# A change to a kernel

A Trainium2 kernel in raw Bass. Each change is traced through the code before it is run; then its result is given, and at the end why.

## The inputs

From the reference program:

~~~python
D_MODEL = 1024
BATCH = 1
SEQ = 256
DEPTH = 2
HEAD_DIM = 64
N_Q_HEADS = 8
N_KV_HEADS = 2
GQA_GROUP = N_Q_HEADS // N_KV_HEADS
ATTN_WIDTH = N_Q_HEADS * HEAD_DIM
KV_WIDTH = N_KV_HEADS * HEAD_DIM
N_CONV_GROUPS = 8
CONV_WIDTH = N_CONV_GROUPS * HEAD_DIM
MIX_WIDTH = ATTN_WIDTH + CONV_WIDTH
CONV_K = 3
WINDOW = 128
BLOCK = 128
D_FF = 2816
NORM_EPS = 1e-6
Q_END = ATTN_WIDTH
K_END = Q_END + KV_WIDTH
V_END = K_END + KV_WIDTH
CB_END = V_END + CONV_WIDTH
CC_END = CB_END + CONV_WIDTH
CH_END = CC_END + CONV_WIDTH
IN_WIDTH = CH_END
DEPTH_2 = 1
N_META = 16
GRID_W = 64
EPS = 1e-6
MLA_HEADS = 8
MLA_NOPE = 128
MLA_ROPE = 64
MLA_V = 128
MLA_Q_RANK = 256
MLA_KV_RANK = 256
MLA_WIDTH = MLA_HEADS * MLA_V
ROPE_BASE = 10000.0
Q_BLOCK = 128
NA_HEADS = 16
NA_HEAD_DIM = 64
NA_WIDTH = NA_HEADS * NA_HEAD_DIM
NA_WIN_R = 8
NA_WIN_C = 16
D_INNER = MLA_WIDTH + NA_WIDTH
IN_SIZES = (MLA_Q_RANK, MLA_KV_RANK, MLA_ROPE, MLA_WIDTH, NA_WIDTH, NA_WIDTH, NA_WIDTH, NA_WIDTH)
def setup_inputs(seed=0):
    out = dict(first_inputs(seed))
    for name, value in second_inputs(seed + 1).items():
        if name != "x":
            out[name + "_2"] = value
    return out
def setup_inputs(seed=0):
    import zlib
    import numpy as np
    out = dict(_drawn_inputs(seed))
    spreads = {}
    factors = {'attn_sink': 4.513,
     'norm_w_2': 6.012,
     'q_lat_norm_w_2': 8.0,
     'kv_lat_norm_w_2': 8.0,
     'mla_qn_w_2': 8.0,
     'mla_qpe_w_2': 8.0,
     'mla_kn_w_2': 8.0,
     'mla_kpe_w_2': 8.0,
     'na_q_norm_w_2': 8.0,
     'na_k_norm_w_2': 8.0,
     'na_meta_bias_2': 3.65}
    for name, (base, spread) in spreads.items():
        noise = np.random.default_rng([zlib.crc32(name.encode()), seed]).standard_normal(out[name].shape)
        drawn = base * np.exp(spread * noise) if base else spread * noise
        out[name] = jnp.asarray(drawn.astype(out[name].dtype))
    for name, factor in factors.items():
        out[name] = (out[name] * factor).astype(out[name].dtype)
    return out
~~~

## The kernel

This version passes the check below. Parts that the changes do not touch are left out, as marked.

~~~python
from contextlib import ExitStack
import numpy as np
import concourse.bass as bass
from concourse import mybir
F32 = mybir.dt.float32
F32R = mybir.dt.float32r
ACT = mybir.ActivationFunctionType
ALU = mybir.AluOpType
AX_X = mybir.AxisListType.X
P = 128
D = 1024
KT = D // P
T = 256
META = 16
TM = T + META
LAYERS = 2
FF = 2816
FT = FF // P
EPS = 1e-6
MASKED = -1e30
HEADS, HD, BLK = 8, 64, 128
QT = HEADS * HD // P
CT = 4
MH, MN, MR = 8, 128, 64
NH = 16
GW, WR, WC = 64, 4, 16
QC, KC = 32, 40
HS = TM + 48
KW = KC * WR
# ... lines 30 to 33 left out
SLOTS = 4
# ... lines 35 to 46 left out
        self.pieces, self.start, self.before, self.w8, self.cols = pieces, start, before, w8, cols
# ... lines 48 to 51 left out
def plan_layer():
    phases, before, w8 = {}, [0] * SLOTS, 0
    for name, pieces, start, cols in (
        ("gu1", GU, 0, PT8), ("dn1", DN, 0, PTD), ("qkv", QKV, 0, PT8), ("conv", CONV, 0, PT8),
        ("wout", WOUT, CONV % SLOTS, PT8), ("gu2", GU, 0, PT8), ("dn2", DN, 0, PTD),
    ):
        phases[name] = Phase(pieces, start, list(before), w8, cols)
        before = [b + u for b, u in zip(before, slot_uses(pieces, start))]
        if cols == PT8:
# ... lines 61 to 86 left out
CONV_ORDER = [(0, 0), (0, 1), (0, 2), (1, 0), (1, 1), (1, 2), (2, 0), (2, 1), (3, 0), (3, 1), (2, 2), (3, 2)]
MIX_ORDER = [0, QT, 1, QT + 1, 2, 3, QT + 2, QT + 3]
# ... lines 89 to 94 left out
TOKENS = {"kv": TM, "kpe": TM, "ql": T, "kn": TM, "qn": T, "qpe": T, "naq": T, "nak": TM, "gate": T}
# ... lines 96 to 101 left out
def build(nc, xT, metaT, w8, wd, small, mats, btab, rope, colmask, metabias, relbias, out):
    with ExitStack() as ctx:
        def sem(name):
            return ctx.enter_context(nc.semaphore(name))
        def sb(name, shape, dt=F32, stack=ctx):
            return stack.enter_context(nc.sbuf_tensor(name, shape, dt))
# ... lines 108 to 122 left out
        pr_all = sb("probs", [P, 4 * TM])
        PT = sb("probs_T", [P, 4, 3 * BLK])
        S, Pr = (a[:, 0:6 * BLK].rearrange("p (s c) -> p s c", s=2) for a in (s_all, pr_all))
        S4, Pr4 = (a[:].rearrange("p (s c) -> p s c", s=4) for a in (s_all, pr_all))
        Sn = s_all[:, 0:4 * NW].rearrange("p (s c) -> p s c", s=4)
        Prn = pr_all[:, 0:8 * BLK].rearrange("p (s c) -> p s c", s=4)
# ... lines 129 to 135 left out
        nm = sb("neg_max", [P, 2 * NH])
# ... lines 137 to 139 left out
        rec = sb("reciprocals", [P, 2 * NH])
        vmask = sb("meta_rows", [P, 1])
        fin = sb("final_gains", [P, 2 * KT])
        ident, ones64, rot = mat[:, 0, :], mat[:, 1, :], mat[:, 2, :]
        with ExitStack() as first:
            sb("g_hi_phase", [P, 48], F32, first)
            ghi = sb("g_hi", [P, FT, T], F32R, first)
            glo = sb("g_lo", [P, FT, T], F32R, first)
            bt = sb("btab_sb", [P, HEADS, 3 * BLK], F32, first)
            q32 = sb("q_32", [P, QT, T], F32, first)
            k32 = sb("k_32", [P, T], F32, first)
            v32 = sb("v_32", [P, 2, P], F32, first)
            cc32 = sb("conv_c", [P, T], F32, first)
            u = sb("conv_u", [P, T + 2], F32, first)
            ya = sb("conv_ya", [P, 2, T], F32, first)
            yb = sb("conv_yb", [P, T], F32, first)
            yc = sb("conv_yc", [P, T], F32, first)
            m32 = sb("mix_32", [P, 2, T], F32, first)
            neg_sink = sb("neg_sink", [P, QT, 2], F32, first)
        with ExitStack() as second:
            sb("y_hi_phase", [P, 48], F32, second)
            yhi = sb("y_hi", [P, 16 * T], F32R, second)
            ylo = sb("y_lo", [P, 16 * T], F32R, second)
            k_all = sb("k_heads", [P, 8 * NK], F32, second)
            kn = k_all[:, 0:8 * TM].rearrange("p (h c) -> p h c", h=8)
            kna = k_all[:].rearrange("p (h c) -> p h c", h=8)
            qn = sb("q_heads", [P, 8, T], F32, second)
            qp = sb("q_rope", [P, MH // 2, T], F32, second)
            V = sb("v_heads", [P, 3, D], F32, second)
# ... lines 169 to 179 left out
        KEYS = (0, BLK, TM - BLK)
        latw = {"kv": (0, TM, HS), "ql": (QL0, T, T)}
        bank = [ctx.enter_context(nc.psum_tensor(f"bank{i}", [P, 512], F32)) for i in range(8)]
        SCORE, SCORES, TRANS, OUT, SUM, XSUM = 4, (4, 5), (6, 7), 1, 7, 6
# ... lines 184 to 186 left out
        w_used = [sem(f"w_used{s}") for s in range(SLOTS)]
# ... lines 188 to 209 left out
        sc_done, nm_done, sink_set = sem("sc_done"), sem("nm_done"), sem("sink_set")
        exp_done, den_done, rec_done = sem("exp_done"), sem("den_done"), sem("rec_done")
        tr_done, pt_done, pv_done = sem("tr_done"), sem("pt_done"), sem("pv_done")
        pn_done = sem("pn_done")
# ... lines 214 to 239 left out
        STEPS0 = LAYERS * QT
        NA0 = U0 + 2 * MH
        PAIRS = NH // 2
        def wait_output(eng, outs, n):
            piece = outs[n][2]
            if ends_piece(outs, n):
                eng.wait_ge(w_used[piece % SLOTS], uses2(piece))
# ... lines 247 to 250 left out
        def conv_bank(jj, kind):
            return bank[2 if (jj, kind) == (CT - 2, 2) else (2, 3, 0)[kind]][:, 0:T]
        def score_bank(step, hh, mla):
            at = step % 2 * NW
            return bank[2 * (step % 2) + hh][:, 0:TM] if mla else bank[hh][:, at:at + NW]
        def key_window(b):
            return slice(0, NW) if b == 0 else slice(NK - NW, NK)
        def probs_window(v):
            at = 0 if v % 4 < 2 else NK - NW - EDGE
            return Prn[:, v % 4, at:at + NW]
        def value_tiles(b):
            return ((0, EDGE, 0), (1, P, EDGE)) if b == 0 else ((1, P, 0), (2, EDGE, P))
        C_LOADS = 16 * 6
        def first_square(k):
            return (s_all, pr_all)[k // 4][:, k % 4 * T:(k % 4 + 1) * T]
        @block.sync
        def _(sp):
            for s in raw_full:
                sp.sem_inc(s, 16 * PRIME)
            def load_x(p):
                half = slice(p * KT // 2, (p + 1) * KT // 2)
                sp.dma_start(x[:, half, 0:T], xT[:, half]).then_inc(x_loaded[p], 16)
            def load(src, cols, slot, count):
                sp.wait_ge(lo_ready[slot], count - 1)
                sp.dma_start(raw[:, slot, 0:cols], src).then_inc(raw_full[slot], 16)
            def load_phase(name, l, ffn=None):
                ph = PHASES[name]
                def piece(i, j):
                    src = w8[l * W8_LAYER + (ph.w8 + i) + j * SLOTS] if ffn is None else \
                        wd[l * (2 * DN) + (ffn * DN + i) + j * SLOTS]
                    load(src, ph.cols, ph.slot(i), uses(name, i, l, j))
                if name == "conv":
                    for i, (jj, kind) in enumerate(CONV_ORDER):
                        load(w8[l * W8_LAYER + (ph.w8 + 3 * jj + kind)], ph.cols, ph.slot(i), uses(name, i, l))
                    return
                first = l == 0 and name == "gu1"
                if first:
# ... lines 288 to 292 left out
                with sp.Fori(int(first), ph.pieces // SLOTS) as j:
# ... lines 294 to 330 left out
        def _(pool):
# ... lines 332 to 343 left out
            def add_squares(q, weighted=False):
                for k in range(KT - 1):
                    pool.wait_ge(sq_done[k % 2], q * 4 + k // 2 + 1)
                    if weighted:
# ... lines 348 to 350 left out
                        pool.tensor_scalar(dst, sq[:, k % 2, 0:T], w6[:, k:k + 1], None, ALU.mult).then_inc(wsq_step, 1)
# ... lines 352 to 360 left out
            def final_gains():
                pool.tensor_tensor(g67, sml[:, 6 * KT:7 * KT], sml[:, 7 * KT:8 * KT], ALU.mult)
                pool.tensor_tensor(w6, sml[:, 6 * KT:7 * KT], sml[:, 6 * KT:7 * KT], ALU.mult).then_inc(fin_set, 1)
# ... lines 364 to 366 left out
            def meta_squares():
                pool.wait_ge(c_loaded, C_LOADS)
                pool.tensor_tensor(msq, xm, xm, ALU.mult).then_inc(msq_step, 1)
# ... lines 370 to 390 left out
            for l in range(LAYERS):
# ... lines 392 to 394 left out
                for jj in range(CT):
# ... lines 396 to 401 left out
                    for n, at in enumerate((yj, yb[:], yc[:])):
                        pool.tensor_scalar(at, u[:, 2 - n:T + 2 - n], tap[2 - n], None, ALU.mult).then_inc(y_step, 1)
# ... lines 404 to 408 left out
                    pool.tensor_tensor(yj, yj, rs[:, 0, 0:T], ALU.mult).then_inc(y_step, 1)
# ... lines 410 to 420 left out
            for step in range(NH):
# ... lines 422 to 430 left out
                for hh in range(2):
                    mask = cmask[:, b].unsqueeze(2).broadcast_to([P, KC, WR])
                    ins = pool.tensor_tensor(rel[:, s0 + hh, at:at + KW].rearrange("p (k r) -> p k r", r=WR),
                                             grid[:, hh, k0:k0 + KC], mask, ALU.add)
                    ins.then_inc(rel_ready, 1)
        @block.scalar
        def _(act):
# ... lines 438 to 440 left out
            def split(slot, cols, count, at=0):
                act.wait_ge(raw_full[slot], count * 16)
                act.wait_ge(w_used[slot], count - 1)
                act.activation(whi[:, slot, at:at + cols], raw[:, slot, 0:cols], ACT.Copy).then_inc(hi_ready[slot], 1)
            def split_ahead(name, nxt, l, i, j=0, last=True):
                ph, t = PHASES[name], i + LEAD
                if last and t >= ph.pieces:
                    n, t = PHASES[nxt], t - ph.pieces
                    split(n.slot(t), n.cols, uses(nxt, t, l + 1 if nxt == "gu1" else l), tile_at(nxt, t))
                else:
                    split(ph.slot(t), ph.cols, uses(name, t, l, j))
            def square(p, src):
                act.activation(sq[:, p, 0:src.shape[-1]], src, ACT.Square).then_inc(sq_done[p], 1)
            def rstd(total, slot, width, n, count):
                act.activation(lnv[:, slot, 0:n], total, ACT.Ln, scale=1.0 / width, bias=EPS).then_inc(ln_done, 1)
                act.wait_ge(ln_done, count)
                act.activation(rs[:, slot, 0:n], lnv[:, slot, 0:n], ACT.Exp, scale=-0.5).then_inc(rstd_done, 1)
            def final_norm():
# ... lines 459 to 461 left out
                act.activation(lnv[:, 0, 0:T], bank[SUM][:, 0:T], ACT.Ln, scale=1.0 / D, bias=EPS * EPS)\
                   .then_inc(ln_done, 1)
                act.wait_ge(ln_done, 7)
                act.activation(rs[:, 0, 0:T], lnv[:, 0, 0:T], ACT.Exp, scale=-0.5).then_inc(rstd_done, 1)
# ... lines 466 to 468 left out
                act.activation(lnv[:, 0, 0:T], bank[XSUM][:, 0:T], ACT.Ln, scale=1.0 / D, bias=EPS)\
                   .then_inc(ln_done, 1)
                act.wait_ge(ln_done, 8)
                act.activation(rs6, lnv[:, 0, 0:T], ACT.Exp, scale=-0.5).then_inc(rstd_done, 1)
# ... lines 473 to 516 left out
            def qkv(l):
                for i in range(LEAD):
                    split_ahead("qkv", "conv", l, i)
                for i in range(QKV - LEAD, QKV):
                    split_ahead("qkv", "conv", l, i)
            def exp_first(l, p):
                for hh in range(2):
                    u = 2 * p + hh
                    act.wait_ge(nm_done, l * HEADS + u + 1)
                    act.activation(Pr[:, hh, 0:BLK], S[:, hh, 0:BLK], ACT.Exp, bias=nm[:, 2 * u:2 * u + 1],
                                   scale=-1.0, accum_out=sums[:, 2 * u:2 * u + 1])
                    act.activation(Pr[:, hh, BLK:3 * BLK], S[:, hh, BLK:3 * BLK], ACT.Exp,
                                   bias=nm[:, 2 * u + 1:2 * u + 2], scale=-1.0, accum_out=sums[:, 2 * u + 1:2 * u + 2])
                    sink = sml[:, bass.ds(l * HEADS + (G_SINK + hh * QT + p), 1)]
                    act.activation(es[:, 2 * u:2 * u + 2], nm[:, 2 * u:2 * u + 2], ACT.Exp, bias=sink)\
                       .then_inc(exp_done, 1)
            def pt_first(l, p):
                for hh in range(2):
                    u = 2 * p + hh
                    act.wait_ge(tr_done, l * HEADS + u + 1)
                    act.activation(PT[:, u % 4], bank[TRANS[hh]][:, 0:3 * BLK], ACT.Copy).then_inc(pt_done, 1)
# ... lines 538 to 540 left out
            def mix_high(l, jj):
                act.wait_ge(m_done, l * CT + jj + (1 + PRIME))
                act.activation(ghi[:, 4 + jj, :], m32[:, jj % 2], ACT.Copy).then_inc(mix_hi, 1)
            def conv(l):
                for i in range(CONV):
                    q, odd = divmod(i, 2)
                    if i == 2:
                        act.wait_ge(vt_done, l + 1)
                        act.activation(lnv[:, 0, T:TM], bank[OUT][:, T:TM], ACT.Ln, scale=1.0 / D, bias=EPS)\
                           .then_inc(ms_ln, 1)
                        act.activation(v32[:].rearrange("p t c -> p (t c)"), bank[OUT][:, 0:T], ACT.Copy)\
                           .then_inc(v_done, 1)
                        act.wait_ge(ms_ln, l + 1)
# ... lines 554 to 564 stand in the diff
                mix_high(l, CT - 1)
            def wout(l, q):
                for o in range(KT):
                    if o < KT - 1:
                        split_ahead("wout", "gu2", l, o)
# ... lines 570 to 582 left out
            def high_half(slot, half):
# ... lines 584 to 586 left out
                ins = act.activation(whi[:, slot, to + at:to + at + PT8 // 2], raw[:, slot, at:at + PT8 // 2], ACT.Copy)
                ins.then_inc(half_hi if half == 0 else hi_ready[slot], 1)
# ... lines 589 to 678 left out
            def mla_attention():
                for i in range(MH + 3):
# ... lines 681 to 685 left out
                    if 1 <= i <= MH:
                        for hh in range(2):
                            v = unit(0, i - 1, hh)
                            act.wait_ge(tr_done, U0 + v + 1)
                            act.activation(PT[:, v % 4], bank[4 + hh][:, 0:3 * BLK], ACT.Copy).then_inc(pt_done, 1)
# ... lines 691 to 694 left out
            def pair_gate(m):
                if m < 8:
                    act.wait_ge(w_used[(FILL0 + m) % SLOTS], uses2(FILL0 + m))
# ... lines 698 to 726 left out
        def _(dve):
            for s in (*lo_ready, *gate_scaled, *up_scaled, *g_mul, *x_ready, cc_done, u_done, m_done):
                dve.sem_inc(s, PRIME)
            def split(slot, cols, count, at=0):
                dve.wait_ge(hi_ready[slot], count)
                dve.tensor_tensor(wlo[:, slot, at:at + cols], raw[:, slot, 0:cols],
                                  whi[:, slot, at:at + cols].bitcast(F32), ALU.subtract).then_inc(lo_ready[slot], 1)
# ... lines 734 to 748 left out
            def final_norm():
# ... lines 750 to 753 left out
                for k in range(KT + 1):
                    if k < KT:
                        dve.scalar_tensor_tensor(out=h32[:, k % 4, 0:T], in0=x[:, k, 0:T], scalar=g67[:, k:k + 1],
                                                 in1=rs[:, 0, 0:T], op0=ALU.mult, op1=ALU.mult).then_inc(h32_done, 1)
                    if k > 0:
                        low(7, k - 1, (k - 1) % 4)
            def final_x(k):
                if k == 0:
                    dve.wait_ge(rstd_done, 8)
                dve.scalar_tensor_tensor(out=x[:, k, 0:T], in0=x[:, k, 0:T], scalar=sml[:, 6 * KT + k:6 * KT + k + 1],
                                         in1=rs6, op0=ALU.mult, op1=ALU.mult).then_inc(fx_done, 1)
            def gate_up(name, nxt, l, w, q, ahead):
                n11 = l * (2 * HALF) + w * HALF
                def lap(j, last, done=0):
                    for r in range(SLOTS):
# ... lines 769 to 771 left out
                        dve.wait_ge(w_used[r], uses(name, i, l, j))
                        if r % 2 == 0:
                            if p == 0:
                                dve.wait_ge(rstd_done, q + 1)
                            dve.tensor_tensor(sq[:, p, 0:T], bank[2 * p][:, 0:T], rs[:, 0, 0:T], ALU.mult)\
# ... lines 777 to 779 left out
                        else:
                            dve.tensor_tensor(g32[:, p], bank[2 * p + 1][:, 0:T], rs[:, 0, 0:T], ALU.mult)\
# ... lines 782 to 784 left out
                            dve.tensor_tensor(g32[:, p], g32[:, p], sg[:, p], ALU.mult).then_inc(g_mul[p], 1)
# ... lines 786 to 796 left out
            def down(name, nxt, l, q):
                def lap(j, last):
                    for r in range(SLOTS):
                        i = r if not last else DN - SLOTS + r
                        split_ahead(name, nxt, l, i, j, last)
                        if r % 2:
                            p, o2 = r // 2, j if not last else KT // 2 - 1
                            dve.wait_ge(w_used[r], uses(name, i, l, j))
                            xo = x[:, o2 * 2 + p, 0:T]
                            dve.scalar_tensor_tensor(out=xo, in0=bank[4 + p][:, 0:T], scalar=0.5, in1=xo,
                                                     op0=ALU.mult, op1=ALU.add).then_inc(x_ready[p], 1)
# ... lines 808 to 813 left out
            def qkv(l):
                rstd = rs[:, 0, 0:T]
                dst = [q32[:, j, :] for j in range(QT)] + [k32[:], m32[:, 0, :]]
                dve.wait_ge(rstd_done, l * 3 + 2)
                for i in range(QKV):
                    dve.wait_ge(w_used[PHASES["qkv"].slot(i)], uses("qkv", i, l))
                    if i == QT:
                        dve.scalar_tensor_tensor(out=dst[i], in0=bank[i % 4][:, 0:T], scalar=HD ** -0.5, in1=rstd,
                                                 op0=ALU.mult, op1=ALU.mult).then_inc(qkv_done, 1)
                    else:
                        dve.tensor_tensor(dst[i], bank[i % 4][:, 0:T], rstd, ALU.mult).then_inc(qkv_done, 1)
# ... lines 825 to 831 left out
                dve.tensor_tensor(rs[:, 1, 0:T], rstd, rstd, ALU.mult).then_inc(rs2_done, 1)
            def negate_sinks(l, p):
                for hh in range(2):
                    at = G_SINK + p // QT * HEADS + hh * QT + p % QT
                    ins = dve.tensor_scalar(neg_sink[:, p % QT, hh:hh + 1], sml[:, bass.ds(l * HEADS + at, 1)], -1.0, None,
                                            ALU.mult)
                ins.then_inc(sink_set, 1)
            def neg_max_first(l, p):
                dve.wait_ge(sink_set, l * QT + p + 1)
                dve.wait_ge(sc_done, l * HEADS + 2 * p + 2)
                negate_sinks(l, p + 1)
                for hh in range(2):
                    u, h = 2 * p + hh, hh * QT + p
                    for b, cols in enumerate((slice(0, BLK), slice(BLK, 3 * BLK))):
                        ins = dve.tensor_tensor_reduce(S[:, hh, cols], bank[SCORES[hh]][:, cols], bt[:, h, cols],
                                                       -1.0, neg_sink[:, p, hh:hh + 1], ALU.add, ALU.min,
                                                       nm[:, 2 * u + b:2 * u + b + 1])
                    ins.then_inc(nm_done, 1)
            def normalise_first(l, p):
                c = 4 * p
                dve.wait_ge(exp_done, l * HEADS + 2 * p + 2)
                dve.tensor_tensor(den[:, c:c + 4], sums[:, c:c + 4], es[:, c:c + 4], ALU.add).then_inc(den_done, 1)
                dve.wait_ge(den_done, l * QT + p + 1)
                dve.reciprocal(rec[:, c:c + 4], den[:, c:c + 4]).then_inc(rec_done, 1)
                dve.wait_ge(rec_done, l * QT + p + 1)
                for hh in range(2):
                    for b, cols in enumerate((slice(0, BLK), slice(BLK, 3 * BLK))):
                        at = c + 2 * hh + b
                        ins = dve.tensor_scalar(Pr[:, hh, cols], Pr[:, hh, cols], rec[:, at:at + 1], None, ALU.mult)
                    ins.then_inc(pn_done, 1)
            def mix_low(l, n, src):
                k = MIX_ORDER[n]
                dve.wait_ge(mix_hi, l * 8 + n + 1)
                dve.tensor_tensor(glo[:, k, :], src, ghi[:, k, :].bitcast(F32), ALU.subtract).then_inc(mix_lo, 1)
            def gated(l, jj):
                i = CONV_ORDER.index((jj, 2))
                dve.wait_ge(w_used[PHASES["conv"].slot(i)], uses("conv", i, l))
                dve.wait_ge(y_step, (l * CT + jj) * 6 + (6 + PRIME))
                dve.tensor_tensor(m32[:, jj % 2], conv_bank(jj, 2), ya[:, jj % 2], ALU.mult).then_inc(m_done, 1)
            def conv(l):
                dve.wait_ge(b_loaded, 16)
                dve.wait_ge(const_set, 2)
                for i in range(CONV):
                    jj, kind = CONV_ORDER[i]
                    c = l * CT + jj
                    slot, count = PHASES["conv"].slot(i), uses("conv", i, l)
                    q, odd = divmod(i, 2)
                    if not odd and q < QT:
                        neg_max_first(l, q)
                    if not odd and 2 <= q < QT + 2:
                        mix_low(l, MIX_ORDER.index(q - 2), bank[OUT][:, 0:T])
                    if odd or q >= QT:
# ... lines 884 to 886 left out
                    if kind == 0:
                        dve.wait_ge(w_used[slot], count)
                        dve.wait_ge(rs2_done, l + 1)
                        dve.wait_ge(u_done, c + PRIME)
                        dve.tensor_tensor(cc32[:], bank[2][:, 0:T], rs[:, 1, 0:T], ALU.mult).then_inc(cc_done, 1)
                    if kind == 1:
                        dve.wait_ge(w_used[slot], count)
                        dve.wait_ge(cc_done, c + (1 + PRIME))
                        dve.wait_ge(y_step, c * 6 + (PRIME if jj == 0 else PRIME - 3))
                        dve.tensor_tensor(u[:, 2:T + 2], bank[3][:, 0:T], cc32[:], ALU.mult).then_inc(u_done, 1)
                    if not odd and q < QT:
                        normalise_first(l, q)
                    if i >= 2 and CONV_ORDER[i - 2][1] == 2:
                        jm = CONV_ORDER[i - 2][0]
                        mix_low(l, MIX_ORDER.index(QT + jm), m32[:, jm % 2])
                    if not odd and q < QT:
                        split_ahead("conv", "wout", l, i)
                mix_low(l, MIX_ORDER.index(QT + CT - 2), m32[:, (CT - 2) % 2])
                gated(l, CT - 1)
                mix_low(l, MIX_ORDER.index(QT + CT - 1), m32[:, (CT - 1) % 2])
            def wout(l, q):
                for o in range(KT):
                    dve.wait_ge(w_used[PHASES["wout"].slot(o)], uses("wout", o, l))
# ... lines 910 to 919 left out
            for hh in range(2):
                at = G_SINK + hh * QT
                ins = dve.tensor_scalar(neg_sink[:, 0, hh:hh + 1], sml[:, at:at + 1], -1.0, None, ALU.mult)
            ins.then_inc(sink_set, 1)
            def first_low(k):
                h = slice(k * HS, k * HS + T)
                dve.wait_ge(h_hi, k + 1)
                dve.scalar_tensor_tensor(out=hlo[:, h], in0=x[:, k, 0:T], scalar=sml[:, k:k + 1],
                                         in1=hhi[:, h].bitcast(F32), op0=ALU.mult, op1=ALU.subtract).then_inc(h_lo, 1)
            def low_half(slot, half):
# ... lines 930 to 935 left out
                ins = dve.tensor_tensor(wlo[:, slot, w], raw[:, slot, at:at + PT8 // 2], whi[:, slot, w].bitcast(F32),
                                        ALU.subtract)
                ins.then_inc(half_lo if half == 0 else lo_ready[slot], 1)
# ... lines 939 to 971 left out
            dve.reduce_sum(vmask[:], ident[:, P - META:P], AX_X).then_inc(second_set, 1)
# ... lines 973 to 983 left out
            def silu(count, j, gate, taken):
                dve.wait_ge(th_done, count + 1)
                dve.scalar_tensor_tensor(out=sgate[:, j], in0=sg[:, count % 2], scalar=1.0, in1=gate,
                                         op0=ALU.add, op1=ALU.mult).then_inc(taken, 1)
            def y_product(y, o):
# ... lines 989 to 994 left out
                dve.scalar_tensor_tensor(out=dst, in0=o, scalar=0.5, in1=gate,
                                         op0=ALU.mult, op1=ALU.mult).then_inc(y_done, 1)
# ... lines 997 to 1000 left out
            def projections(outs, st):
                for n in range(len(outs) + LAG + 3):
# ... lines 1003 to 1005 left out
                    if i in st["ropes"]:
# ... lines 1007 to 1015 left out
                        dve.tensor_tensor(dst, Pr[:, 0, 0:nt], Pr[:, 1, 0:nt], ALU.add).then_inc(rope_done, 1)
# ... lines 1017 to 1029 left out
                    if g is not None:
                        dve.wait_ge(rstd_done, 8 + g + 1)
                        for i in st["groups"][g]:
# ... lines 1033 to 1052 left out
                            for dst, src, rstd in parts:
                                ins = dve.scalar_tensor_tensor(
                                    out=dst, in0=src, scalar=sml[:, gain:gain + 1],
                                    in1=rstd, op0=ALU.mult, op1=ALU.mult)
                            ins.then_inc(pj_taken, 1)
# ... lines 1058 to 1082 left out
            def normalise(v, probs):
                c = v % 32
                dve.wait_ge(exp_done, U0 + v + 2)
                dve.reciprocal(rec[:, c:c + 2], sums[:, c:c + 2]).then_inc(rec_done, 1)
                dve.wait_ge(rec_done, STEPS0 + v // 2 + 1)
                for hh in range(2):
                    pr = probs(v + hh)
                    dve.tensor_scalar(pr, pr, rec[:, c + hh:c + hh + 1], None, ALU.mult).then_inc(pn_done, 1)
# ... lines 1091 to 1112 left out
            def pair_neg_max(p):
                for t in range(2):
                    for hh in range(2):
# ... lines 1116 to 1120 left out
                        dve.tensor_tensor_reduce(Sn[:, i % 4], score_bank(t, hh, False), rel[:, i % 4], -1.0, 3.0e38,
                                                 ALU.add, ALU.min, nm[:, c:c + 1]).then_inc(nm_done, 1)
            def taken(m):
# ... lines 1124 to 1126 left out
                else:
                    dve.wait_ge(w_used[piece % SLOTS], uses2(piece))
# ... lines 1129 to 1154 left out
            for o in range(8):
                piece = FILL0 + FILL + o
                split2(piece + LEAD)
                dve.wait_ge(w_used[piece % SLOTS], uses2(piece))
# ... lines 1159 to 1162 left out
        def _(pe):
            for s in w_used:
                pe.sem_inc(s, PRIME)
            def product(o, slot, t, xh, xl, first, last, n=P, at=0):
                h, lo = (w[:, slot, at + t * P:at + (t + 1) * P] for w in (whi, wlo))
                pe.matmul(o, h, xh, start=first, stop=False)
                pe.matmul(o, h, xl, start=False, stop=False)
                return pe.matmul(o, lo, xh, start=False, stop=last)
            def hcols(k, n=T):
                return hhi[:, k * HS:k * HS + n], hlo[:, k * HS:k * HS + n]
            def tile8(o, slot, n=T, at=0):
                for k in range(KT):
                    mm = product(o, slot, k, *hcols(k, n), k == 0, k == KT - 1, at=at)
                mm.then_inc(w_used[slot], 1)
            def first_pair(name, ready, q):
                for k in (*range(KT - 1), KT - 1):
                    for o in (1, 0) if k == KT - 1 else (0,):
# ... lines 1180 to 1182 left out
                        mm = product(bank[o][:, 0:T], o, k, *hcols(k), k == 0, k == KT - 1, at=tile_at(name, o))
                        if k == KT - 1:
                            mm.then_inc(w_used[o], 1)
                    if k == KT - 2:
                        ready(1)
                        sum_norm(q)
                        for k1 in range(KT - 1):
                            product(bank[1][:, 0:T], 1, k1, *hcols(k1), k1 == 0, False, at=tile_at(name, 1))
# ... lines 1191 to 1208 left out
            def sum_squares(p, count, first, last, n, total, lhs):
                pe.wait_ge(sq_done[p], count)
                pe.matmul(bank[total][:, 0:n], lhs, sq[:, p, 0:n], start=first, stop=last)\
                  .then_inc(sq_used[p], 1)
            def gate_up(name, l, w, q):
# ... lines 1214 to 1217 left out
                if q == 0:
                    for r in range(2):
                        for k in range(KT):
# ... lines 1221 to 1226 left out
                            mm = product(bank[r][:, 0:T], r, k, *hcols(k), k == 0, k == KT - 1, at=tile_at(name, r))
                        mm.then_inc(w_used[r], 1)
                else:
                    first_pair(name, lambda r: ready(r, 0), q)
                for r in range(2, SLOTS):
# ... lines 1232 to 1234 left out
                    tile8(bank[r][:, 0:T], r, at=tile_at(name, r))
                with pe.Fori(1, GU // SLOTS) as j:
                    for r in range(SLOTS):
                        ready(r, j)
                        tile8(bank[r][:, 0:T], r)
            def down(name, l, w, q):
                n11 = l * (2 * HALF) + w * HALF
                def lap(j):
                    for r in range(SLOTS):
# ... lines 1244 to 1249 left out
                        for k in range(HALF):
                            f = half * HALF + k
                            mm = product(bank[4 + p][:, 0:T], r, k, ghi[:, f, :], glo[:, f, :], f == 0, f == FT - 1)
                        mm.then_inc(w_used[r], 1)
                with pe.Fori(0, DN // SLOTS) as j:
                    lap(j)
            def qkv(l, q):
                first_pair("qkv", lambda i: pe.wait_ge(lo_ready[PHASES["qkv"].slot(i)], uses("qkv", i, l)), q)
                for i in range(2, QKV):
# ... lines 1259 to 1262 left out
                    tile8(bank[i % 4][:, 0:T], slot)
            def scores_first(l, p):
# ... lines 1265 to 1268 left out
                for q, k in ((slice(0, BLK), slice(0, BLK)), (slice(BLK, T), slice(0, T))):
                    for hh in range(2):
                        r = slice(hh * HD, (hh + 1) * HD)
                        mm = pe.matmul(bank[SCORES[hh]][:, q.start:q.start + k.stop], q32[r, p, q], k32[r, k],
                                       start=True, stop=True)
                        if q.start:
                            mm.then_inc(sc_done, 1)
            def transposes_first(l, p):
                for hh in range(2):
                    u = 2 * p + hh
                    pe.wait_ge(pn_done, l * HEADS + u + 1)
                    if p > 0:
                        pe.wait_ge(pt_done, l * HEADS + u - 1 + PRIME)
                    for b in range(3):
                        tr = pe.transpose(bank[TRANS[hh]][:, b * BLK:(b + 1) * BLK], Pr[:, hh, b * BLK:(b + 1) * BLK], ident)
                    tr.then_inc(tr_done, 1)
            def pv_first(l, p):
                if p == 0:
                    pe.wait_ge(v_done, l + 1)
                else:
                    pe.wait_ge(mix_lo, l * 8 + MIX_ORDER.index(p - 1) + 1)
                pe.wait_ge(pt_done, l * HEADS + 2 * p + (2 + PRIME))
                for t, q, cols in ((0, slice(0, T), slice(0, T)), (1, slice(BLK, T), slice(T, 3 * BLK))):
                    for hh in range(2):
                        c = slice(hh * HD, (hh + 1) * HD)
                        mm = pe.matmul(bank[OUT][c, q], v32[:, t, c], PT[:, (2 * p + hh) % 4, cols], start=t == 0,
                                       stop=t == 1, skip_group_check=True)
                        if t == 1:
                            mm.then_inc(pv_done, 1)
            def conv(l):
                pe.wait_ge(c_loaded, C_LOADS)
                scores_first(l, 0)
                for i in range(CONV):
                    jj, kind = CONV_ORDER[i]
                    slot = PHASES["conv"].slot(i)
                    pe.wait_ge(lo_ready[slot], uses("conv", i, l))
                    if i == 0:
                        pe.wait_ge(qkv_done, l * QKV + QKV - 1)
                    if (jj, kind) == (CT - 2, 2):
                        pe.wait_ge(cc_done, l * CT + (CT + PRIME))
                    elif (jj, kind) == (CT - 1, 2):
# ... lines 1310 to 1316 stand in the diff
                        pe.matmul(bank[OUT][:, T:TM], ones[:], msq[:, 0], start=True, stop=True)
                        pe.wait_ge(qkv_done, l * QKV + QKV)
                        for t in range(2):
                            tr = pe.transpose(bank[OUT][:, t * P:(t + 1) * P], m32[:, 0, t * P:(t + 1) * P], ident)
                        tr.then_inc(vt_done, 1)
                    if i % 2 and 2 <= q < QT + 2:
# ... lines 1323 to 1330 stand in the diff
                    pe.wait_ge(lo_ready[slot], uses("wout", i, l))
                pe.wait_ge(u_done, (l + 1) * CT + PRIME)
                pe.wait_ge(m_done, l * CT + (CT - 1 + PRIME))
                s0, s1 = PHASES["wout"].slot(0), PHASES["wout"].slot(1)
                for n, k in enumerate(MIX_ORDER):
                    pe.wait_ge(mix_lo, l * 8 + n + 1)
                    a = product(bank[2][:, 0:T], s0, k, ghi[:, k, :], glo[:, k, :], n == 0, n == KT - 1)
                    b = product(bank[3][:, 0:T], s1, k, ghi[:, k, :], glo[:, k, :], n == 0, n == KT - 1)
                a.then_inc(w_used[s0], 1)
                b.then_inc(w_used[s1], 1)
                for o in range(2, KT):
# ... lines 1342 to 1344 left out
                    for k in range(KT):
                        mm = product(bank[2 + o % 2][:, 0:T], slot, k, ghi[:, k, :], glo[:, k, :], k == 0, k == KT - 1)
                    mm.then_inc(w_used[slot], 1)
# ... lines 1348 to 1361 left out
            def turn_values(outs, i):
                j = outs[i][1]
                pe.wait_ge(nav_copied, j + 1)
                for n, at in enumerate((0, EDGE, EDGE + P)):
                    tr = pe.transpose(bank[out_bank(outs, i)][:, n * P:(n + 1) * P], PT[:, j % 2, at:at + P], ident)
                tr.then_inc(nav_turned, 1)
            def run(outs, n, st_n0):
# ... lines 1369 to 1371 left out
                if kind == "kv":
                    if k == 0:
# ... lines 1374 to 1379 left out
                        for i in range(KT):
                            pe.wait_ge(h_lo, 7 * KT + i + 1)
                            for a in range(2):
                                mm = product(bank[a][:, 0:TM], a, i, *hcols(i, TM), i == 0, i == KT - 1,
                                             at=tile_at("gu1", a))
                                if i == KT - 1:
                                    mm.then_inc(w_used[a], 1)
                    return
                if kind in ("kpe", "ql", "naq", "nak", "gate"):
                    begin(piece)
                    for i in range(KT):
                        mm = product(o[:, 0:TOKENS[kind]], slot, i, *hcols(i, TOKENS[kind]), i == 0, i == KT - 1,
# ... lines 1392 to 1394 left out
                elif kind in ("kn", "qn", "qpe"):
# ... lines 1396 to 1400 left out
                    for i in range(2):
                        c = src + i * step
                        mm = product(o[:, 0:TOKENS[kind]], slot, 2 * (k % 4) + i, yhi[:, c:c + wid],
                                     ylo[:, c:c + wid], i == 0, i == 1)
                elif kind == "uv":
# ... lines 1406 to 1410 left out
                    for i in range(2):
# ... lines 1412 to 1415 left out
                        mm = pe.matmul(o[:], yhi[:, c:c + P], wl, start=False, stop=i == 1)
                else:
                    f = k % 4
                    def values(kp_, ft):
                        s = (piece - 3 + kp_) % SLOTS
                        b = bank[out_bank(outs, n - f + ft)][:, 0:TM]
                        for i in range(2):
                            at = i * 512 + ft * P
                            wh, wl = whi[:, s, at:at + P], wlo[:, s, at:at + P]
                            xh, xl = hcols(2 * kp_ + i, TM)
                            pe.matmul(b, wh, xh, start=kp_ + i == 0, stop=False)
                            pe.matmul(b, wh, xl, start=False, stop=False)
                            mm = pe.matmul(b, wl, xh, start=False, stop=kp_ == 3 and i == 1)
                        return mm
                    if f == 0:
                        for kp_ in range(3):
                            begin(piece - 3 + kp_)
                            for ft in range(4):
                                if kp_ == 0 and k == 0 and ft == 3:
                                    pe.wait_ge(pj_taken, st_n0 + n - 2)
                                mm = values(kp_, ft)
                            mm.then_inc(w_used[(piece - 3 + kp_) % SLOTS], 1)
# ... lines 1438 to 1440 left out
                    mm = values(3, f)
                mm.then_inc(w_used[slot] if last else pj_done, 1)
# ... lines 1443 to 1483 left out
            def mla_transposes(step):
                for hh in range(2):
# ... lines 1486 to 1489 left out
                    for n, c in enumerate(KEYS):
                        tr = pe.transpose(bank[4 + hh][:, n * BLK:(n + 1) * BLK], Pr4[:, v % 4, c:c + BLK], ident)
                    tr.then_inc(tr_done, 1)
            def mla_values(step):
# ... lines 1494 to 1496 left out
                for hh in range(2):
                    v, h, at = unit(0, step, hh), 2 * p + hh, hh * T + t * P
                    pe.wait_ge(pt_done, U0 + v + (1 + PRIME))
                    for n in range(3):
                        mm = pe.matmul(bank[6 + p % 2][:, at:at + P], V[:, n, h * P:(h + 1) * P],
                                       PT[:, v % 4, n * BLK:(n + 1) * BLK], start=n == 0, stop=n == 2)
                    mm.then_inc(pv_done, 1)
# ... lines 1504 to 1521 left out
            def pair_transposes(p):
                for hh in range(2):
                    pe.wait_ge(pn_done, NA0 + 4 * p + 3 + hh)
                    for t in range(2):
                        for n, c in enumerate((0, P if t else EDGE)):
                            at = (2 * t + n) * BLK
                            tr = pe.transpose(bank[4 + hh][:, at:at + BLK], Prn[:, 2 * t + hh, c:c + BLK], ident)
                    tr.then_inc(tr_done, 1)
            def pair_values(p):
# ... lines 1531 to 1535 left out
                for t in range(2):
                    for n, (tile, rows, _) in enumerate(value_tiles(t)):
                        for hh in range(2):
                            h = 2 * p + hh
                            mm = pe.matmul(bank[2 + p % 2][hh * HD:(hh + 1) * HD, t * P:(t + 1) * P],
# ... lines 1541 to 1544 left out
            def fill(m, ks):
# ... lines 1546 to 1554 left out
                for k in ks:
                    xh, xl = hcols(k) if m < 8 else (yhi[:, k * T:(k + 1) * T], ylo[:, k * T:(k + 1) * T])
                    mm = product(fill_out(m), piece % SLOTS, k, xh, xl, k == 0, k == KT - 1)
                if ks[-1] == KT - 1:
                    mm.then_inc(w_used[piece % SLOTS], 1)
            def last_pair(o, k):
# ... lines 1561 to 1565 left out
                mm = product(bank[o][:, 0:T], slot, k, yhi[:, y], ylo[:, y], k == 0, k == KT - 1)
# ... lines 1567 to 1582 left out
            def y_tiles(o, slot, y0):
                for k in range(KT):
                    y = slice((y0 + k) * T, (y0 + k + 1) * T)
                    mm = product(o, slot, k, yhi[:, y], ylo[:, y], k == 0, k == KT - 1)
# ... lines 1587 to 1607 left out
    before = 0 if outs is MLA else sum(not ends_piece(MLA, i) for i in range(len(MLA)))
# ... lines 1609 to 1612 left out
    for n, (kind, k, piece) in enumerate(outs):
# ... lines 1614 to 1617 left out
        if kind in NORM_WIDTH:
# ... lines 1619 to 1647 left out
def kernel(**inputs):
# ... lines 1649 to 1680 left out
    for n, (kind, _, _) in enumerate(MLA):
# ... lines 1682 to 1687 left out
    def cols(v):
# ... lines 1689 to 1716 left out
    bias = a["na_rel_bias_2"][0].reshape(NH, -1)
    at = [((np.arange(6)[None, :, None] + 5 - half) * RELC + WC - 1 + c[None, None, :] - c[:, None, None])
          for half in range(2)]
# ... lines 1720 to 1735 left out
~~~

## The check

Each version is built for the chip and then run in the instruction-level simulator with its race detector on. The run must end, and the outputs must be finite and agree with the reference within bounds. A version can fail by a data race, a semaphore race, a deadlock, NaN or inf, wrong values, a read of memory that it has not written, or a refusal by the build. The simulator fills memory that was never written with NaN and refuses most reads of bytes that still belong to an earlier tile.

## Change 1, to the kernel above

~~~diff
--- before.py
+++ after.py
@@ -554,11 +554,11 @@
                         act.activation(rs[:, 0, T:TM], lnv[:, 0, T:TM], ACT.Exp, scale=-0.5).then_inc(ms_done, 1)
                     if not odd and 2 <= q < QT + 2:
                         out_high(l, q - 2)
-                    if not odd and 1 <= q < QT + 1:
-                        pt_first(l, q - 1)
                     if not odd and q < QT:
                         exp_first(l, q)
                     split_ahead("conv", "wout", l, i)
+                    if not odd and 1 <= q < QT + 1:
+                        pt_first(l, q - 1)
                     if i >= 2 and CONV_ORDER[i - 2][1] == 2:
                         mix_high(l, CONV_ORDER[i - 2][0])
                 mix_high(l, CT - 2)
@@ -1310,7 +1310,11 @@
                         pe.wait_ge(m_done, l * CT + (CT - 2 + PRIME))
                     else:
                         pe.wait_ge([cc_done, u_done, m_done][kind], l * CT + (jj + PRIME))
-                    tile8(conv_bank(jj, kind), slot)
+                    for k in range(KT):
+                        if k == KT // 2 and i % 2 == 0 and 1 <= i // 2 < QT + 1:
+                            transposes_first(l, i // 2 - 1)
+                        mm = product(conv_bank(jj, kind), slot, k, *hcols(k), k == 0, k == KT - 1)
+                    mm.then_inc(w_used[slot], 1)
                     q = (i + 1) // 2
                     if i == 1:
                         pe.wait_ge(msq_step, 4)
@@ -1323,8 +1327,6 @@
                         pv_first(l, q - 2)
                     if i % 2 and q < QT:
                         scores_first(l, q)
-                    if i % 2 and q < QT + 1:
-                        transposes_first(l, q - 1)
             def wout(l, q):
                 for i in range(2):
                     slot = PHASES["wout"].slot(i)
~~~

### Trace

1. The diff, in order.
 - ACT `conv`: `pt_first(l, q - 1)` moves from before `exp_first(l, q)` to after `split_ahead`. It touches `PT`, banks 6/7, `tr_done`, `pt_done`; `exp_first` touches `S`, `Pr`, `sums`, `es`, `nm_done`, `exp_done`.
 - PE `conv`: `tile8(conv_bank(jj, kind), slot)` is opened into a k loop, with `transposes_first(l, i // 2 - 1)` at k = 4 for even i from 2 to 8. It touches banks 2/3/0, 6/7, `Pr`, `pn_done`, `tr_done`, `w_used`.
 - PE `conv`: the call `transposes_first(l, q - 1)` at odd i is deleted.

2. Trips of the transposes. With QT = 4, the old condition `i % 2 and q < QT + 1` gave i = 1, 3, 5, 7 with p = 0, 1, 2, 3. The new condition gives i = 2, 4, 6, 8 with p = 0, 1, 2, 3. Every pair is still transposed once, so `tr_done` reaches the same totals.

3. Does the transpose disturb the open accumulation group? `conv_bank` gives bank 2, 3 or 0; `TRANS` is banks 6 and 7. The Trainium skill's PSUM page says `first_mm` clears bits only in the bank holding the output, so the half-built sum survives. The opened loop has the same start and stop as `tile8`, and `mm` is its last product, so `w_used[slot]` is incremented after the final k.

4. Does `pv_first(0)` at i = 3 still find its input? It waits `pt_done` at `2 * p + (2 + PRIME)`. ACT issues `pt_first(0)` at its i = 2, which waits `tr_done` from PE's tile 2, ahead of i = 3 on PE. The last case, `pv_first(3)`, comes at i = 9 after transposes at i = 8. This order holds.

5. Is there a cycle? PE in tile 2q waits `pn_done` for pair q-1. DVE raises it in `normalise_first(q - 1)` at its i = 2q-2, after `exp_first(q - 1)` at ACT's i = 2q-2. ACT's `pt_first(q - 1)` at i = 2q waits on the middle of tile 2q, whose weights were split in an earlier ACT iteration by `split_ahead`. DVE's wait for tile 2q follows that normalisation. No cycle appears in the printed lines.

6. Who protects `Pr`? `Pr[:, hh, ...]` has two slots, indexed by hh only, so pair q overwrites pair q-1. `exp_first(q)` writes it as `act.activation(Pr[:, hh, 0:BLK], ...)`; `transposes_first(q - 1)` reads `Pr[:, hh, b * BLK:(b + 1) * BLK]`. Before the change, ACT ran `pt_first(q - 1)` first, with `act.wait_ge(tr_done, l * HEADS + u + 1)`: for q = 1 that is `tr_done` >= 1 and 2, so both transposes had finished reading. Now this wait stands after the write.

7. Does another wait order it? For l = 0, q = 1, `exp_first` waits `nm_done` >= 3. DVE's `neg_max_first(1)` waits `sc_done` >= 4, from `scores_first(0, 1)`, which PE issues at the end of i = 1. The transposes of pair 0 come later, after half of tile 2. So `nm_done` says nothing about them. `vt_done` on ACT at i = 2 also comes from PE's i = 1. DVE at i = 1 waits `w_used` of tile 1, also earlier.

8. Could ACT's weight split close it? `act.wait_ge(w_used[slot], count - 1)` for tile t concerns the preceding use of its slot, four tiles earlier for t of 4 or more. At ACT's i = 1, t = 1 + LEAD; LEAD's line is left out, but only a LEAD of 5 or more would reach tile 2, beyond the four slots. `split_ahead(..., 2)` comes after the exponentials.

9. Middle and last trips. At q = 2, `out_high(0)` precedes the write; its body is left out, but the visible producer `pv_first(0)` is on PE at i = 3, before the transposes of pair 1 at i = 4. At q = 3, pair 2 is transposed at i = 6, while `scores_first(3)` is at i = 5: the same gap. At q = 4 there is no exponential, so that trip is clear.

10. On this path ACT may overwrite `Pr` while PE has yet to read pair q-1; PE would then turn unnormalised values of the next pair. `pn_done` orders only the earlier normalisation against the read. Wrong values would be a consequence, but the unordered write and read are met first with the race detector on. The forecast is a data race on `Pr` between ACT's `exp_first(q)` and PE's `transposes_first(q - 1)`, first at q = 1.

Verdict before the run: it fails with a data race (chance of passing: 4 in 100).

### Result

The version failed with a data race.

~~~text
RaceCondition: Single-core race (core 0)
WRITE(probs) without proper synchronization with prior op READ(probs) which is PE instruction #1828, but this WRITE is only synchronized with PE instructions through #1815.
Prior Instruction I-5861 :  PE Matmult wait:S[pn_done]>=1 out=[dt.float32@bank6_set:[[512, 128], [1, 128]]] in=[dt.float32@mats_sb_set:[[384, 128], [1, 128]], dt.float32@probs_set:[[1088, 128], [1, 128]]] start_tensor_calc=True stop_tensor_calc=True is_transpose=True tile_size=(128, 128) tile_position=(0, 0) 
Current Instruction I-1414 : ACT Activation wait:S[nm_done]>=3 out=[dt.float32@probs_set:[[1088, 128], [1, 128]], dt.float32@row_sums_set+4:[[32, 128], [1, 1]]] in=[dt.float32@scores_sb_set:[[1088, 128], [1, 128]], dt.float32@neg_max_set+4:[[32, 128], [1, 1]], -1, 0] func=ActivationFunctionType.Exp 
~~~

## Trying a fix

Steps 6, 7 and 10 found it: `probs` is `Pr`, the ACT write (I-1414, `nm_done` >= 3) is `exp_first(0, 1)`, and PE #1828 is a pair-0 transpose, beyond #1815. The exponentials need their own `tr_done` wait; `pt_first` can then stay where the change put it.

~~~diff
--- before.py
+++ after.py
@@ -523,4 +523,6 @@
                 for hh in range(2):
                     u = 2 * p + hh
+                    if p > 0:
+                        act.wait_ge(tr_done, l * HEADS + u - 1)
                     act.wait_ge(nm_done, l * HEADS + u + 1)
                     act.activation(Pr[:, hh, 0:BLK], S[:, hh, 0:BLK], ACT.Exp, bias=nm[:, 2 * u:2 * u + 1],
~~~

Unit u - 2 used the same half of `Pr`, and its transpose raises `tr_done` to `l * HEADS + u - 1`, so each write now follows that read. The risk is a deadlock: ACT at i = 2q waits for the middle of tile 2q, which needs `pn_done` and `pt_done` from i = 2q - 2 and weights likely split earlier. Pair 3 is covered by `pt_first(3)` before the next layer. A pass is expected. Chance of passing: 88 in 100.

The patched version passed the check.

The run confirms that the added `tr_done` wait closes the race and brings no deadlock under the check; the patched version was not run on a chip. The fix's remark that the weights were likely split earlier rested on the left-out line of `LEAD`. It cures the fault, half by half of `Pr`. It gives up the overlap of each half's exponentials with the previous pair's transpose of that half. Moving `pt_first` back above `exp_first` would restore the order too, but takes back that move.

## Why change 1 failed

A buffer may be rewritten only after its last reader has finished, and a wait covers only what comes before the increment that it counts. In the original, `pt_first(l, q - 1)` ran first on ACT, and its waits on `tr_done` protected `Pr` as well as the copy. The Trainium skill's architecture page says engines run in parallel and unsynchronised access to the same memory is a real hazard, so a chip could turn the wrong probabilities; no chip run shows it.

The trace in hindsight. Steps 6 and 7 decided it. The message confirms the trip q = 1 and settles step 8's doubt about the left-out `LEAD`, since no weight split had synchronised ACT with the transposes. Step 9 rested partly on the left-out body of `out_high`; the races it forecast for q = 2 and q = 3 were never seen, as the failing run stopped at the first, and the patched version puts the same wait before those trips.

To carry over. When a wait on a reader's completion is moved after other work on its engine, check whether that work rewrites the buffer being read, and trace each remaining wait to the last instruction of the reading engine that it covers.
